# A change to a kernel

A Trainium2 kernel in raw Bass. Each change is traced through the code before it is run; then its result is given, and at the end why.

## The inputs

From the reference program:

~~~python
D_MODEL = 1024
BATCH = 1
SEQ = 512
DEPTH = 1
CTX_LEN = 256
GRID_W = 64
ROPE_THETA = 10000.0
NORM_EPS = 1e-6
Q_BLOCK = 128
A_HEADS = 4
A_HEAD_DIM = 64
A_WIDTH = A_HEADS * 2 * A_HEAD_DIM
B_HEADS = 8
B_NOPE = 64
B_ROPE = 32
B_VDIM = 64
B_Q_RANK = 256
B_KV_RANK = 128
B_WIDTH = B_HEADS * B_VDIM
MIX_WIDTH = A_WIDTH + B_WIDTH
IN_WIDTH = 3 * A_WIDTH + B_Q_RANK + B_KV_RANK + B_ROPE
SPLIT_POINTS = (A_WIDTH, 2 * A_WIDTH, 3 * A_WIDTH, 3 * A_WIDTH + B_Q_RANK,
                3 * A_WIDTH + B_Q_RANK + B_KV_RANK)
FFN_HIDDEN = -(-8 * D_MODEL // (3 * 256)) * 256
DEPTH_2 = 2
HEAD_DIM = 64
A_HEADS_2 = 8
A_KV_HEADS = 2
NB_KH_MAX = 8
NB_KW = 16
C_HEADS = 16
C_KV_HEADS = 2
C_WINDOW = 128
D_FF = 2816
CONV_W = 3
LN_EPS = 1e-5
RMS_EPS = 1e-6
NEG = -1e30
DN_ALPHA = (2 * DEPTH_2) ** 0.25
DN_BETA = (8 * DEPTH_2) ** -0.25
N_EVEN = (DEPTH_2 + 1) // 2
N_ODD = DEPTH_2 // 2
A_Q = A_HEADS_2 * HEAD_DIM
A_KV = A_KV_HEADS * HEAD_DIM
B_W = B_HEADS * HEAD_DIM
def setup_inputs(seed=0):
    out = dict(first_inputs(seed))
    for name, value in second_inputs(seed + 1).items():
        if name != "x":
            out[name + "_2"] = value
    return out
def setup_inputs(seed=0):
    import zlib
    import numpy as np
    out = dict(_drawn_inputs(seed))
    spreads = {}
    factors = {'b_ada': 4.52,
     'q_a_norm': 8.0,
     'kv_a_norm': 8.0,
     'w_q_up': 2.722,
     'diff_lambda': 4.334,
     'diff_subln': 6.333,
     'ctx_2': 5.414,
     'ada_b_2': 5.933,
     'ev_q_gain_2': 8.0,
     'ev_k_gain_2': 8.0,
     'ev_rpb_2': 8.0,
     'od_sink_2': 8.0,
     'ffn_conv_b_2': 8.0}
    for name, (base, spread) in spreads.items():
        noise = np.random.default_rng([zlib.crc32(name.encode()), seed]).standard_normal(out[name].shape)
        drawn = base * np.exp(spread * noise) if base else spread * noise
        out[name] = __import__('jax').numpy.asarray(drawn.astype(out[name].dtype))
    for name, factor in factors.items():
        out[name] = (out[name] * factor).astype(out[name].dtype)
    return out
~~~

## The kernel

This version passes the check below. Parts that the changes do not touch are left out, as marked.

~~~python
import math
from contextlib import ExitStack
import numpy as np
import concourse.bass as bass
from concourse import mybir
F32 = mybir.dt.float32
F32R = mybir.dt.float32r
ALU = mybir.AluOpType
ACT = mybir.ActivationFunctionType
AX = mybir.AxisListType
P = 128
D = 1024
NT = 6
FH = 2816
NEG = -1e30
# ... lines 16 to 32 left out
KK = {}
# ... lines 34 to 36 left out
    KK[_name] = (_n, _n + _w)
    _n += _w
NCON = _n
class Sig:
    def __init__(self, sem, unit):
        self.sem, self.unit, self.n, self.at, self.counting = sem, unit, 0, {}, True
    def up(self, key=0):
        self.n += self.unit
        self.at[key] = self.n
        return self.sem, self.unit
    def __call__(self, key=0):
# ... lines 48 to 51 left out
    def wait_ge(self, sem, value):
        if value > self.had.get(sem.name, 0):
            self.had[sem.name] = value
            self.e.wait_ge(sem, value)
class Count:
    def wait_ge(self, *a, **k):
        return self
# ... lines 59 to 77 left out
class Kit:
    def __init__(self, nc, t, out, ctx):
# ... lines 80 to 84 left out
        self.X = sb("X", 6144)
        self.STG = sb("STG", 4096)
        self.HTL, self.HTH, self.PW = [None] * 3, [], []
        for L in (1, 2):
# ... lines 89 to 92 left out
        self.LOW = sb("LOW", 2048)
# ... lines 94 to 96 left out
        self.CON = sb("CON", NCON)
# ... lines 98 to 101 left out
        self.PS = ctx.enter_context(nc.psum_tensor("PS", [P, 8, 512], F32))
        self.att, self.split_att, self.ff = [], [], []
        for L in range(3):
# ... lines 105 to 129 left out
            self.ff.append(F)
        self.sigs = []
        def sig(name, unit=1):
            s = Sig(ctx.enter_context(nc.semaphore(name)), unit)
            self.sigs.append(s)
            return s
        def sigs(name, n, unit=16):
            return [sig(f"{name}{i}", unit) for i in range(n)]
        self.col_in, self.con_in, self.row_in = (sig(f"{n}_in", 16) for n in ("col", "con", "row"))
# ... lines 139 to 144 stand in the diff
        self.pe_ada = sig("pe_ada")
        self.pe_xt = sig("pe_xt")
        self.pe_half = sig("pe_half")
        self.pe_proj = sig("pe_proj")
# ... lines 149 to 170 left out
        self.dv_bank = sig("dv_bank")
        self.dv_turned = sig("dv_turned")
        self.dv_bias = sig("dv_bias")
        self.dv_max = sig("dv_max")
# ... lines 175 to 197 left out
        self.ac_plain = sig("ac_plain")
# ... lines 199 to 201 left out
        self.ac_out = sig("ac_out")
# ... lines 203 to 211 left out
        self.pl_table = sig("pl_table")
# ... lines 213 to 223 left out
    def rows(self, name):
        return self.ROWS[:, RR[name][0]:RR[name][1]]
    def con(self, name):
        return self.CON[:, KK[name][0]:KK[name][1]]
    def x(self, tt):
        return self.X[:, tt * 1024:(tt + 1) * 1024]
# ... lines 230 to 232 left out
    def ps(self, key):
        return self.PS[:, self.bank.get(key, 0), :]
# ... lines 235 to 237 left out
    def part(self, j, u):
# ... lines 239 to 245 left out
    def weights_free(self, L, pi, h):
# ... lines 247 to 250 left out
        last = ups_of(L - 1)[-1]
        return [self.pe_up((L - 1, last, len(GROUPS[L - 1]) - 1, 1))] if h == 0 else self.ends(("ff", L - 1))
# ... lines 253 to 255 left out
            v = RB[:, 4096 * h:4096 * h + 2048], RB[:, 4096 * h + 2048:4096 * h + 4096]
        else:
            v = (HT[:, 0:2048], HT[:, 2048:4096]) if h == 0 else (HT[:, 4096:6144], REG[:, 10240:12288])
        return [x.rearrange("p (a b) -> p a b", a=4) for x in v]
# ... lines 260 to 265 stand in the diff
    def latents(self):
        return (self.LOW[:, 0:1024].rearrange("p (c t) -> p c t", c=2), self.LOW[:, 1024:1792],
                self.LOW[:, 1792:1984].rearrange("p (c t) -> p c t", c=6))
    def reg(self, L, a, b, c=None):
        v = self.att[L]["REG"][:, a:b]
        return v if c is None else v.rearrange("p (c t) -> p c t", c=c)
    def small(self, kind, i, j=0, n=1):
        a = {"att": (0, 4, 16), "rms": (64, 4, 6), "ln": (88, 17, 6), "head": (190, 24, 2), "sub": (88, 48, 1),
             "b": (190, 6, 8), "lam": (250, 2, 1)}[kind]
        o = a[0] + a[1] * (i % a[2]) + j
        return self.SM[:, o:o + n]
# ... lines 277 to 288 left out
        for part in ("HH", "HL"):
# ... lines 290 to 331 left out
    def result(self, name, q):
        return self.ps(("out", name, q))[:, 0:P] if name == "B" else self.PS[:, self.result_bank(name, q), 384:512]
# ... lines 334 to 357 left out
CHUNKS = [WIDE, NARROW, WIDE]
PLAN = [ffn_plan(c) for c in CHUNKS]
GROUPS = [[(0, LAT)], [(0, LAT), (1, CTX)], [(0, LAT)]]
# ... lines 361 to 385 left out
def sync_program(k, e, w):
# ... lines 387 to 440 left out
    def neighbourhood(hp):
        for h in (2 * hp, 2 * hp + 1):
            if hp == 1:
                w.wait_ge(*k.pe_score((1, 23)))
# ... lines 445 to 451 stand in the diff
        free[h] = [k.dv_plo((0, 0, h, 1))]
    free[1] = [k.pe_shift("first")]
    for j in range(2):
        for u in range(4):
            if (j, u) == (1, 3):
                first(0)
            e.dma_start(k.part(j, u), wk(t["w_ada"], 2 * u, 2, 1024 * j, 1024)).then_inc(*k.part_in[4 * j + u].up())
    first(1)
# ... lines 460 to 469 left out
    for L in (1, 2):
# ... lines 471 to 480 left out
def tensor_program(k, e, w):
# ... lines 482 to 491 left out
    def ada(first, last):
        for i in range(first, last):
# ... lines 494 to 496 left out
            for v in vecs(i):
                a = k.ACC[:, v * 1024:(v + 1) * 1024]
                w.wait_ge(*k.con_in())
# ... lines 500 to 517 left out
    def turn_x(L, vec, tts, cs=range(8)):
        w.wait_ge(*k.con_in())
# ... lines 520 to 538 left out
    def turn(L, u, kind, tt):
        base = scratch(L, u)
        if kind == "b":
            if tt >= 2:
                w.wait_ge(*k.ac_plain((L, u, "cq")))
# ... lines 544 to 548 left out
            w.wait_ge(*k.ac_plain((L, u, "ckv")))
            b = take(("turn", L, u))
            e.transpose(PS[:, b, 0:P], k.X[:, base + 512:base + 640], ident).then_inc(*k.pe_turn.up((L, u)))
# ... lines 552 to 602 left out
    class Att:
# ... lines 604 to 609 left out
        def score(self, mm):
            n = self.n
            S = k.scores(self.name, n)
# ... lines 613 to 651 left out
    class PairAtt:
# ... lines 653 to 657 left out
        def score_pair(self, p, mms):
# ... lines 659 to 661 left out
            S = [k.scores(self.name, n) for n in (2 * p, 2 * p + 1)]
# ... lines 663 to 686 left out
        def out_one(self, i, v):
# ... lines 688 to 690 left out
            for c in range(6):
                m = e.matmul(k.result(self.name, i), pt[:, c * P:(c + 1) * P], v(c), start=c == 0, stop=c == 5)
            m.then_inc(*k.pe_out.up((self.name, i)))
            freed[b] = [k.ac_out((self.name, i))]
# ... lines 695 to 700 stand in the diff
                for j in range(2):
                    m = e.matmul(k.result(self.name, p)[64 * j:64 * j + 64, :], vs[j](c),
                                 self.turned_p(2 * p + j)[:, c * P:(c + 1) * P], start=c == 0, stop=c == nkt - 1)
            m.then_inc(*k.pe_out.up((self.name, p)))
            freed[b] = [k.ac_out((self.name, p))]
    def full_mm(l, kt):
        return [(0, 512, l, kt[:, 0:512]), (512, 256, l, kt[:, 512:768])]
    def packed_pairs(a, items):
        def turned(n):
            a.turn(n, n % 4, items[n // 2]["nkt"], k.dv_p((a.name, n)))
        def result(p):
            a.out_pair(p, items[p]["v"], items[p]["nkt"])
        for p, it in enumerate(items):
# ... lines 714 to 743 left out
    def w_out(L, bg):
        for x in (k.dv_end, k.ac_end, k.pl_end):
            w.wait_ge(*x(("att", L)))
# ... lines 747 to 763 left out
    def ffn(L, bg):
        F, plan, chunks, groups = k.ff[L], PLAN[L], CHUNKS[L], GROUPS[L]
        HH, HL = k.halves(L)
        for gi, (vec, tts) in enumerate(groups):
# ... lines 768 to 774 left out
        def up(pi, gi, wh, wl):
            T = len(groups[gi][1]) * P
            def three(b, j, c, first, last):
                h_, l_ = wh[:, c, j * P:(j + 1) * P], wl[:, c, j * P:(j + 1) * P]
                e.matmul(PS[:, b, 0:T], h_, HH[gi][:, c, :], start=first, stop=False)
                e.matmul(PS[:, b, 0:T], h_, HL[gi][:, c, :], start=False, stop=False)
                return e.matmul(PS[:, b, 0:T], l_, HH[gi][:, c, :], start=False, stop=last)
            if pi == 0:
                bs = [take(("up", L, pi, gi, j)) for j in range(2)]
                for c in range(8):
                    w.wait_ge(*k.dv_lo(("fx", L, gi, c)))
                    w.wait_ge(*k.dv_wlo((L, pi, c // 4)))
                    for j in range(2):
                        m = three(bs[j], j, c, c == 0, c == 7)
                        if c == 7:
                            m.then_inc(*k.pe_up.up((L, pi, gi, j)))
            else:
                bs = []
                for j in range(2):
                    bs.append(take(("up", L, pi, gi, j)))
                    for c in range(8):
                        w.wait_ge(*k.dv_wlo((L, pi, c // 4)))
                        m = three(bs[j], j, c, c == 0, c == 7)
                    m.then_inc(*k.pe_up.up((L, pi, gi, j)))
            if L == 0:
                freed[bs[0]], freed[bs[1]] = [k.ac_y((L, pi, gi))], [k.dv_y((L, pi, gi))]
            else:
                freed[bs[0]], freed[bs[1]] = [k.dv_y((L, pi, gi, 0))], [k.dv_y((L, pi, gi, 1))]
        def down(pi, gi, tt, b, c, units, us):
# ... lines 804 to 807 left out
            for i in units:
                w.wait_ge(*k.dv_lo((L, made_at[us[0] + c + i], gi)))
                ah, al = AH[:, c + i, s], AL[:, c + i, s]
                first, last = c + i == 0, c + i == len(us) - 1
# ... lines 812 to 856 left out
    def rows(j):
        w.wait_ge(*k.ac_cs())
        for kk in range(8):
# ... lines 860 to 865 left out
            if (j, kk) == (0, 1):
                m.then_inc(*k.pe_shift.up("first"))
    def columns(j):
        bs = [take(("shift", j, h)) for h in range(2)]
        w.wait_ge(*k.con_in())
# ... lines 871 to 896 left out
        h, tt = i // 4, LAT[i % 4]
# ... lines 898 to 912 left out
    def turn_up(g, i, kind):
        n = 10 * g + i
        w.wait_ge(*(k.pl_rope(("up", n)) if kind == "qup" else k.pl_kr(("up", n))))
        w.wait_ge(*(k.ac_plain(("up", n)) if kind == "qup" else k.dv_bank(("up", n))))
# ... lines 917 to 959 left out
    w.wait_ge(*k.ac_plain(("up", 19)))
    a = Att("B", 3)
    items = []
    for g in range(2):
        QB, KB, VB = b_views(k, g)
# ... lines 965 to 971 left out
    e.drain().then_inc(*k.pe_end.up(("att", 0)))
# ... lines 973 to 977 left out
    for L in (1, 2):
# ... lines 979 to 985 left out
        e.drain().then_inc(*k.pe_end.up(("att", L)))
# ... lines 987 to 1030 left out
def turned_to(k, L, u):
    _, pi, kind, tt = UNITS[L][u]
    at, lat = slice(tt * P, (tt + 1) * P), slice((tt - 2) * P, (tt - 1) * P)
# ... lines 1034 to 1040 left out
    return k.reg(2, 0, 4096, 8)[:, 4 * (pi - 1):4 * pi, lat], 0.125
def value_view(k, L, kind):
    if L == 0:
        return k.reg(0, 5120, 8192, 6)
    if L == 1:
        return k.reg(1, 3840, 4608, 6) if kind == "kva" else k.reg(1, 10752, 13824, 6)
    return k.reg(2, 4864, 5632, 6)
def b_views(k, g):
    base, R = 6656 * g, k.att[0]["REG"]
    return (R[0:96, base:base + 2048].rearrange("p (c t) -> p c t", c=4),
            R[0:96, base + 2048:base + 5120].rearrange("p (c t) -> p c t", c=4), k.reg(0, base + 5120, base + 6656, 6))
# ... lines 1052 to 1057 stand in the diff
            for tt in ALL:
                mm, vs = [], []
                for h in ((hp, hp + 4) if part == 0 else (2 * hp, 2 * hp + 1)):
# ... lines 1061 to 1073 stand in the diff
def layer2_items(k):
    QA, KA, VA = k.reg(2, 0, 4096, 8), k.reg(2, 4096, 4864), k.reg(2, 4864, 5632, 6)
    out = []
    for hp in range(8):
        for tt in LAT:
# ... lines 1079 to 1081 left out
            nk = 256 + P * len(near)
            mms = []
            for s in range(2):
                q, kt = QA[64 * s:64 * s + 64, hp, i0 * P:(i0 + 1) * P], KA[64 * s:64 * s + 64, :]
# ... lines 1086 to 1088 left out
            vs = [lambda i, s=s, lo=lo: VA[:, i if i < 2 else i + lo, s * 64:(s + 1) * 64] for s in range(2)]
# ... lines 1090 to 1092 left out
def layer0_items(k):
    out = []
    for g in range(2):
        QB, KB, VB = b_views(k, g)
        for hp in range(2):
            for tt in LAT:
                hs = (2 * hp, 2 * hp + 1)
                mm = []
                for h in hs:
                    q, kt = QB[:, h, (tt - 2) * P:(tt - 1) * P], KB[:, h, :]
# ... lines 1103 to 1108 left out
def bias_place(h):
    return 13824 + h % 4 * 896 if h % 4 < 2 else (h % 4 - 2) * 896
# ... lines 1111 to 1115 left out
def residuals(L):
    tts = [tt for _, ts in GROUPS[L] for tt in ts]
    last = len(CHUNKS[L]) - 1
    return [(g, h, tt) for g in range(last) for h in range(2) for tt in tts] + [(last, h, tt) for tt in tts for h in range(2)]
def added_by_dve(L, g, tt):
    last = GROUPS[L][-1][1][-1]
# ... lines 1122 to 1136 left out
def vector_program(k, e, w):
    PS, X = k.PS, k.X
    def ada(first, last):
        for i in range(first, last):
            layer, j, _ = ADA[i]
            for c in range(8):
                raw = k.ADAW[:, c % 2 * 1024:(c % 2 + 1) * 1024]
                for v in vecs(i):
                    a, col = k.ACC[:, v * 1024:(v + 1) * 1024], (16 if layer else 0) + v * 8 + c
                    w.wait_ge(*k.ada_landed(i, c))
                    w.wait_ge(*k.ac_cs())
                    if c == 0:
                        if ada_before(i, v) is not None:
                            w.wait_ge(*k.pe_ada((ada_before(i, v), v)))
                        e.tensor_scalar(a, raw, k.CS[:, col:col + 1], None, ALU.mult).then_inc(*k.dv_ada.up((i, c, v)))
# ... lines 1152 to 1158 left out
            for v in vecs(i):
# ... lines 1160 to 1165 left out
                else:
# ... lines 1167 to 1174 left out
                    sh, sc, g, b = k.mod(layer, v, 2), k.mod(layer, v, 3), *(k.cols("lg", 16 * layer - 16 + 8 * x, 8) for x in range(2))
                    w.wait_ge(*k.dv_fold((layer, v, 0)))
                    e.tensor_tensor(k.mod(0, 1, 2), sc, b, ALU.mult).then_inc(*k.dv_fold.up((layer, v, 1)))
                    w.wait_ge(*k.dv_fold((layer, v, 1)))
                    e.tensor_tensor(sh, sh, k.mod(0, 1, 2), ALU.add).then_inc(*k.dv_fold.up((layer, v, 2)))
                    e.tensor_tensor(sc, sc, g, ALU.mult).then_inc(*k.dv_mod.up((layer, v, j)))
# ... lines 1181 to 1189 left out
    def turn_x(L, vec, tts):
        off, n = tts[0] * P, len(tts) * P
        sh, sc = k.mod(L, vec, 0), k.mod(L, vec, 1)
        hh, hl = k.ht(L)
        def low(c):
            w.wait_ge(*k.ac_hth((L, vec, c)))
            e.tensor_tensor(hl[:, c, off:off + n], k.turn_place(L, c, n), hh[:, c, off:off + n].bitcast(F32),
                            ALU.subtract).then_inc(*k.dv_htl.up((L, vec, c)))
        for c in range(8):
            if c % 2:
                w.wait_ge(*k.pe_xt((L, vec, c)))
                w.wait_ge(*k.dv_mod((L, vec, 0)))
                w.wait_ge(*k.dv_mod((L, vec, 1)))
                if c >= 4:
# ... lines 1204 to 1210 stand in the diff
        low(6)
        low(7)
    def split(L, pi, h):
# ... lines 1214 to 1218 left out
        for i, x in enumerate((slice(0, 2 * n), slice(2 * n, 4 * n))):
            w.wait_ge(*k.ac_phi((L, pi, h, i)))
            e.tensor_tensor(lo[:, x], raw[:, x], hi[:, x].bitcast(F32), ALU.subtract).then_inc(*k.dv_plo.up((L, pi, h, i)))
    def rope(key, src, n, cosn, sinn, dim, tt, t1, t2):
# ... lines 1223 to 1229 stand in the diff
            sn2 = sn[:, o:4:2, :].unsqueeze(1).to_broadcast([P, n, 2, q])
            m = e.tensor_tensor(t2v[:, :, o:4:2, :], s4[:, :, 1 - o:4:2, :], sn2, ALU.mult)
        m.then_inc(*k.dv_rope.up(key))
    def head_norm(L, u, src, n, gain, base, width, dst, perm):
        key = (L, u)
        sq, xg = X[:, base + 2 * width:base + 2 * width + 64 * n], X[:, base + 3 * width:base + 3 * width + 64 * n]
        ss, a, r = (k.small("head", u, 8 * i, n) for i in range(3))
        w.wait_ge(*k.ac_sq(key))
        e.tensor_reduce(ss, heads(sq, n), AX.X, ALU.add).then_inc(*k.dv_sum.up(key))
# ... lines 1239 to 1242 left out
        e.tensor_tensor(heads(xg, n), heads(src, n), bc_mid(gain, n), ALU.mult).then_inc(*k.dv_bank.up(key))
        w.wait_ge(*k.dv_bank(key))
# ... lines 1245 to 1271 left out
    def projected(L, u, kind, tt):
        ps, base = k.ps(("proj", L, u)), scratch(L, u)
# ... lines 1274 to 1279 left out
        elif kind == "b":
# ... lines 1281 to 1288 left out
            if tt >= 2:
                for s in scratch_free(k, L, u):
                    w.wait_ge(*s)
                w.wait_ge(*k.ac_plain((L, u, "ckv")))
# ... lines 1293 to 1314 left out
        elif kind in ("kb", "qb") and u % 2:
            for s in scratch_free(k, L, u):
                w.wait_ge(*s)
            e.tensor_copy(X[:, base:base + 512], ps).then_inc(*k.dv_bank.up((L, u)))
        elif kind == "vb" and u % 2:
            e.tensor_copy(value_view(k, L, kind)[:, tt, :], ps).then_inc(*k.dv_bank.up((L, u)))
# ... lines 1321 to 1346 left out
    def largest(name, n, nk):
        e.tensor_reduce(k.small("att", n), k.scores(name, n)[:, 0:nk], AX.X, ALU.max, negate=True).then_inc(*k.dv_max.up((name, n)))
    def lowest(s, table, start, out):
        return e.tensor_tensor_reduce(out=s, in0=s, in1=table, scale=-1.0, scalar=start, op0=ALU.add, op1=ALU.min, accum_out=out)
    def total_inverse(name, n):
        w.wait_ge(*k.ac_exp((name, n)))
        e.reciprocal(k.small("att", n, 2), k.small("att", n, 1)).then_inc(*k.dv_rstd.up((name, n)))
    def normal(name, L, n, nk, n_p):
# ... lines 1355 to 1357 left out
        e.tensor_scalar(p, p, k.small("att", n, 2), None, ALU.mult).then_inc(*k.dv_p.up((name, n)))
# ... lines 1359 to 1369 left out
    def pt_tail(name, L, n, nkt, n_p, n_pt):
# ... lines 1371 to 1376 left out
        e.tensor_copy(k.att[L]["HT"][:, o + 512:o + nkt * P], PS[:, k.turned_banks(name) + 1, 0:nkt * P - 512]).then_inc(*k.dv_ptc.up((name, n)))
# ... lines 1378 to 1383 left out
    def pairs(name, L, bg):
        items = items_of(k, L)
        n = 0
        for p, it in enumerate(items):
# ... lines 1388 to 1398 left out
        normal(name, L, n - 1, items[-1]["nk"], 5)
        for i in (n - 3, n - 2, n - 1):
            pt_tail(name, L, i, items[i // 2]["nkt"], 5, 3)
    def packed_pairs(L):
        items = items_of(k, L)
        for p, it in enumerate(items + [None]):
            for n in (2 * p, 2 * p + 1) if it is not None else ():
                S, j = k.scores(L, n), n % 2
# ... lines 1407 to 1419 stand in the diff
                    e.tensor_copy(S[:, nk:nk + 1], sink).then_inc(*k.dv_bias.up((L, n)))
                    w.wait_ge(*k.dv_bias((L, n)))
                    lowest(S[:, 0:nk], it["table"], sink, low).then_inc(*k.dv_max.up((L, n)))
                else:
                    largest(L, n, it["nk"])
            for n in (2 * p, 2 * p + 1):
                if p:
                    pt_tail(L, L, n - 2, items[p - 1]["nkt"], 4, 4)
                if it is not None:
                    normal(L, L, n, it["nk"], 4)
            if out_split(L, p - 1):
                out_weights_low(L, 0, *out_split(L, p - 1))
    def layer_norm(stage, L, tt, ready):
        key, x = (stage, L, tt), k.x(tt)
        st, ag = k.small("ln", tt, 0, 12), k.small("ln", tt, 12, 2)
        a, r, nb = (k.small("ln", tt, i) for i in (14, 15, 16))
# ... lines 1436 to 1445 left out
        e.tensor_scalar(nb, ag[:, 0:1], r, -1.0, ALU.mult, ALU.mult).then_inc(*k.dv_nb.up(key))
# ... lines 1447 to 1457 left out
    def rms(key, tt, ready, gain=None):
# ... lines 1459 to 1469 left out
    def w_out(L, bg):
# ... lines 1471 to 1476 left out
        def low(i):
# ... lines 1478 to 1492 left out
        for i, tt in enumerate(WOUT_TT[L]):
# ... lines 1494 to 1516 left out
    def ffn(L, bg):
# ... lines 1518 to 1521 left out
        at = {x: i for i, x in enumerate(order)}
# ... lines 1523 to 1565 left out
        for gi, (vec, tts) in enumerate(groups):
            T = len(tts) * P
            sh, sc = k.mod(L, vec, 2), k.mod(L, vec, 3)
# ... lines 1569 to 1571 left out
            def low(c):
# ... lines 1573 to 1602 left out
                    ps = [k.ps(("up", L, pi, gi, j)) for j in range(2)]
# ... lines 1604 to 1648 left out
    for tt in ALL:
# ... lines 1650 to 1654 left out
    e.tensor_reduce(lt, heads(LT, 2), AX.X, ALU.add).then_inc(*k.dv_lam.up("sum"))
# ... lines 1656 to 1675 left out
    def a_tail(i):
# ... lines 1677 to 1680 left out
        e.tensor_copy(k.att[0]["HT"][:, o + 512:o + 768], PS[:, 7, 0:256]).then_inc(*k.dv_ptc.up(("A", i)))
# ... lines 1682 to 1697 left out
    for i, tt in enumerate(LAT):
# ... lines 1699 to 1705 left out
    for i, tt in enumerate(LAT):
        cat = heads(k.x(tt)[:, 0:512], 4)
        e.tensor_tensor(cat, cat, bc_in(sr[:, 4 * i:4 * i + 4], 128), ALU.mult).then_inc(*k.dv_sub.up(("cat", tt)))
    def turned_up(n):
        g, i = n // 10, n % 10
        QB, KB, VB = b_views(k, g)
# ... lines 1712 to 1716 left out
            e.tensor_scalar(QB[:, :, i * P:(i + 1) * P], src, S_B, None, ALU.mult).then_inc(*k.dv_turned.up(("up", n)))
        else:
            e.tensor_copy(KB[:, :, (i - 4) * P:(i - 3) * P], src).then_inc(*k.dv_turned.up(("up", n)))
    w.wait_ge(*k.pe_end("A"))
    for g in range(2):
        for i in range(10):
# ... lines 1723 to 1732 left out
            else:
                e.tensor_copy(ov[:, :, 0:64], ps[:, :, 0:64]).then_inc(*k.dv_bank.up(("up", n)))
        turned_up(n)
    pairs("B", 0, bg)
    e.drain().then_inc(*k.dv_end.up(("att", 0)))
# ... lines 1738 to 1742 left out
    for L in (1, 2):
# ... lines 1744 to 1749 left out
        e.drain().then_inc(*k.dv_end.up(("att", L)))
# ... lines 1751 to 1755 left out
def scalar_program(k, e, w):
    t, PS, X = k.t, k.PS, k.X
    def copy(dst, src, scale=None):
        if scale is None:
            return e.activation(dst, src, ACT.Copy)
        return e.activation(dst, src, ACT.Copy, scale=scale)
# ... lines 1762 to 1764 left out
    def rms(key, tt, square, ready):
        for s in ready:
            w.wait_ge(*s)
        e.activation(square, k.x(tt), ACT.Square, accum_out=k.small("rms", tt, 0)).then_inc(*k.ac_sq.up(key))
        root(key, k.small("rms", tt, 1))
    def layer_norm(stage, L, tt):
        key, x = (stage, L, tt), k.x(tt)
        root(key, k.small("ln", tt, 14))
        w.wait_ge(*k.dv_nb(key))
        e.activation(x, x, ACT.Identity, bias=k.small("ln", tt, 16), scale=k.small("ln", tt, 15)).then_inc(*k.ac_ln.up(key))
    def turn_x(L, vec, tts):
        off, n = tts[0] * P, len(tts) * P
        sh, sc = k.mod(L, vec, 0), k.mod(L, vec, 1)
        hh, _ = k.ht(L)
        def high(c):
            w.wait_ge(*(k.dv_ht((L, vec, c)) if c % 2 else k.ac_ht((L, vec, c))))
            copy(hh[:, c, off:off + n], k.turn_place(L, c, n)).then_inc(*k.ac_hth.up((L, vec, c)))
        for c in range(8):
            if c % 2 == 0:
                w.wait_ge(*k.pe_xt((L, vec, c)))
                w.wait_ge(*k.dv_mod((L, vec, 0)))
                w.wait_ge(*k.dv_mod((L, vec, 1)))
                if c >= 4:
# ... lines 1788 to 1794 stand in the diff
        high(6)
        high(7)
    def split(L, pi, h):
        n = PROJ[L][pi][2]
# ... lines 1799 to 1803 left out
        for i, x in enumerate((slice(0, 2 * n), slice(2 * n, 4 * n))):
            copy(hi[:, x], raw[:, x]).then_inc(*k.ac_phi.up((L, pi, h, i)))
    def turned(L, u, kind, tt):
# ... lines 1807 to 1811 left out
        copy(dst, k.ps(("turn", L, u))[:, 0:nch * P].rearrange("p (c t) -> p c t", c=nch), scale).then_inc(*k.ac_turned.up((L, u)))
    def low_rank(u, name, src, dst, j):
        key = (0, u, name)
# ... lines 1815 to 1818 left out
        copy(dst, src, r).then_inc(*k.ac_plain.up(key))
    def projected(L, u, kind, tt):
        ps, base = k.ps(("proj", L, u)), 0 if kind in ("v", "vb") else scratch(L, u)
# ... lines 1822 to 1825 left out
        if kind == "k":
            if tt < 2:
                copy(X[:, base:base + 512], ps).then_inc(*k.ac_plain.up((L, u)))
        elif kind == "v":
            copy(value_view(k, L, kind)[:, tt, :], ps).then_inc(*k.ac_plain.up((L, u)))
        elif kind == "b":
# ... lines 1832 to 1835 left out
            if tt < 2:
                copy(k.latents()[2][:, tt, :], ps[:, 128:160]).then_inc(*k.ac_plain.up((L, u)))
        elif kind == "qa" or kind == "kva" and L == 1:
            n, width = (8, 512) if kind == "qa" else (2, 128)
            e.activation(X[:, base + 2 * width:base + 3 * width], ps[:, 0:width], ACT.Square).then_inc(*k.ac_sq.up((L, u)))
            root((L, u), k.small("head", u, 8, n))
            if kind == "kva":
                w.wait_ge(*k.dv_bank((L, u)))
                copy(value_view(k, L, kind)[:, tt, :], ps[:, 128:256]).then_inc(*k.ac_plain.up((L, u)))
        elif kind == "kva":
# ... lines 1846 to 1849 left out
            copy(value_view(k, L, kind)[:, tt, :], ps[:, 128:256]).then_inc(*k.ac_plain.up((L, u)))
        elif kind in ("kb", "qb") and u % 2 == 0:
            copy(X[:, base:base + 512], ps).then_inc(*k.ac_plain.up((L, u)))
        elif kind == "vb" and u % 2 == 0:
            copy(value_view(k, L, kind)[:, tt, :], ps).then_inc(*k.ac_plain.up((L, u)))
# ... lines 1855 to 1880 left out
    def power(name, L, n, nk, at, sign=1.0):
        w.wait_ge(*k.dv_max((name, n)))
        e.activation(k.att[L]["HT"][:, at * 768:at * 768 + nk], k.scores(name, n)[:, 0:nk], ACT.Exp, bias=k.small("att", n),
                     scale=sign, accum_out=k.small("att", n, 1)).then_inc(*k.ac_exp.up((name, n)))
    def out_weights_high(L, n, h, i):
# ... lines 1886 to 1890 left out
        copy(hi[:, x, :], k.ring(L, h, 4, 512)[:, x, :]).then_inc(*k.ac_wohi.up((L, n, h, i)))
    def pairs(name, L):
        items = items_of(k, L)
        n_p, n_pt = (5, 3) if L == 0 else (4, 4)
        def pt_head(n):
            o, width = (n_p + n % n_pt) * 768, min(4, items[n // 2]["nkt"]) * P
            w.wait_ge(*k.pe_pt((name, n, 0)))
            if n >= n_pt:
                w.wait_ge(*k.pe_out((name, (n - n_pt) // 2)))
            copy(k.att[L]["HT"][:, o:o + width], PS[:, k.turned_banks(name), 0:width]).then_inc(*k.ac_ptc.up((name, n)))
# ... lines 1901 to 1907 stand in the diff
        if L:
            for p, it in enumerate(items):
                if p:
                    pt_head(2 * p - 2)
                for n in (2 * p, 2 * p + 1):
                    place_free(n)
                    power(name, L, n, it["nk"], n % n_p, -1.0 if it["bias"] or "sink" in it else 1.0)
                    if p >= 2 and n % 2 == 0:
                        result(p - 2)
# ... lines 1917 to 1925 left out
        for p, it in enumerate(items):
# ... lines 1927 to 1941 left out
    def w_out(L):
# ... lines 1943 to 1948 left out
        def high(i):
# ... lines 1950 to 1953 left out
            for h in range(2):
                x = slice(h * 512, h * 512 + 512)
                copy(xh[:, x], k.x(tt)[:, x]).then_inc(*k.ac_xh.up((L, tt, h)))
# ... lines 1957 to 1963 left out
        for i, tt in enumerate(WOUT_TT[L]):
# ... lines 1965 to 1969 left out
    def ffn(L):
# ... lines 1971 to 1973 left out
        def split_up(pi):
# ... lines 1975 to 1981 left out
            for i, x in enumerate((slice(0, half), slice(half, a * b))):
                copy(hi[:, x], raw[:, x]).then_inc(*k.ac_whi.up((L, pi, i)))
        split_up(0)
        for gi, (vec, tts) in enumerate(groups):
            T = len(tts) * P
            sh, sc = k.mod(L, vec, 2), k.mod(L, vec, 3)
            for s in k.ends(("wo" if gi else "att", L)):
                w.wait_ge(*s)
            def high(c):
                w.wait_ge(*(k.dv_y(("fx", L, gi, c)) if c % 2 else k.ac_y(("fx", L, gi, c))))
                copy(HH[gi][:, c, :], F["TMP"][:, c % 4 * 512:c % 4 * 512 + T]).then_inc(*k.ac_hi.up(("fx", L, gi, c)))
            for c in range(8):
                if c % 2 == 0:
# ... lines 1995 to 2001 left out
                    e.activation(F["TMP"][:, c % 4 * 512:c % 4 * 512 + T], k.ps(("fx", L, gi, c))[:, 0:T], ACT.Identity,
                                 bias=sh[:, c:c + 1], scale=sc[:, c:c + 1]).then_inc(*k.ac_y.up(("fx", L, gi, c)))
# ... lines 2004 to 2007 left out
        for pi, q in enumerate(plan):
# ... lines 2009 to 2012 left out
            if q[0] == "up":
                i = ups.index(pi)
                us = chunks[q[1]]
                for gi, (vec, tts) in enumerate(groups):
# ... lines 2017 to 2021 left out
                        ps = k.ps(("up", L, pi, gi, j))[:, 0:T]
# ... lines 2023 to 2039 left out
                    copy(k.acts(L, us)[gi][0][:, q[2] - us[0], :], z).then_inc(*k.ac_hi.up((L, pi, gi)))
# ... lines 2041 to 2048 left out
    for tt in ALL:
        if tt == 2:
            e.dma_start(k.CON[:, :], t["con"]).then_inc(*k.con_in.up())
        src = t["ctx"][tt * P:(tt + 1) * P, :] if tt < 2 else t["x"][(tt - 2) * P:(tt - 1) * P, :]
        e.dma_start(k.x(tt), src).then_inc(*k.x_in[tt].up())
    e.dma_start(k.ROWS[:, :], t["rows"].to_broadcast([P, NROW])).then_inc(*k.row_in.up())
    w.wait_ge(*k.col_in())
    e.activation(k.CS[:, :], k.cols("c", 0, 32), ACT.Silu).then_inc(*k.ac_cs.up())
    for tt in ALL:
# ... lines 2058 to 2062 left out
    for j in range(2):
        w.wait_ge(*k.pe_shift((j, 0)))
        copy(k.ACC[0:2, j * 1024:j * 1024 + 512], k.ps(("row", j, 0))[0:2, :]).then_inc(*k.ac_row.up(j))
# ... lines 2066 to 2068 left out
    def a_head(i):
# ... lines 2070 to 2073 left out
        copy(k.att[0]["HT"][:, o:o + 512], PS[:, 6, :]).then_inc(*k.ac_ptc.up(("A", i)))
    def a_result(i):
        w.wait_ge(*k.pe_out(("A", i)))
        w.wait_ge(*k.dv_rstd(("A", 2 * i)))
        copy(k.x(LAT[i % 4])[:, i // 4 * P:(i // 4 + 1) * P], k.result("A", i),
             k.small("att", 2 * i, 2)).then_inc(*k.ac_out.up(("A", i)))
# ... lines 2080 to 2096 left out
    for i, tt in enumerate(LAT):
        w.wait_ge(*k.ac_out(("A", 12 + i)))
        e.activation(X[:, 512 * i:512 * i + 512], k.x(tt)[:, 0:512], ACT.Square).then_inc(*k.ac_sq.up(("cat", i)))
    root("cat", k.small("sub", 0, 16, 16))
    def turned_up(n):
        g, i = n // 10, n % 10
        QB, KB, VB = b_views(k, g)
# ... lines 2104 to 2107 left out
        if i < 4:
            copy(QB[:, :, i * P:(i + 1) * P], src, S_B).then_inc(*k.ac_turned.up(("up", n)))
        else:
            copy(KB[:, :, (i - 4) * P:(i - 3) * P], src).then_inc(*k.ac_turned.up(("up", n)))
    for tt in LAT:
        w.wait_ge(*k.pe_turn(("cat", tt)))
        w.wait_ge(*k.dv_lam("sub"))
        copy(k.x(tt)[:, 0:512], k.ps(("cat", tt)), k.NLT[:, 1:2]).then_inc(*k.ac_cat.up(tt))
    w.wait_ge(*k.pe_end("A"))
    for g in range(2):
        QB, KB, VB = b_views(k, g)
        for i in range(10):
# ... lines 2120 to 2124 left out
            if i < 4:
                w.wait_ge(*k.dv_rope(("up", n)))
                copy(heads(X[:, o:o + 384], 4)[:, :, 0:64], ps[:, :, 0:64]).then_inc(*k.ac_plain.up(("up", n)))
            else:
                w.wait_ge(*k.dv_bank(("up", n)))
                copy(heads(VB[:, tt, :], 4), ps[:, :, 64:128]).then_inc(*k.ac_plain.up(("up", n)))
        turned_up(n)
    pairs("B", 0)
    e.drain().then_inc(*k.ac_end.up(("att", 0)))
# ... lines 2134 to 2137 left out
    for L in (1, 2):
# ... lines 2139 to 2143 left out
        for tt in ALL if L == 1 else LAT:
            w.wait_ge(*k.spilled[tt](L))
        pairs(L, L)
        e.drain().then_inc(*k.ac_end.up(("att", L)))
# ... lines 2148 to 2151 left out
def gpsimd_program(k, e, w):
    t, X = k.t, k.X
# ... lines 2154 to 2183 left out
        elif kind in ("qa", "q2"):
# ... lines 2185 to 2196 left out
    def windows():
        w.wait_ge(*k.con_in())
        w.wait_ge(*k.row_in())
        for nk, parts in ((640, {0: None, 256: "mlo", 384: None, 512: "mhi"}), (512, {0: None, 384: "mhi"})):
# ... lines 2201 to 2206 left out
        e.tensor_scalar(k.sinks(), k.rows("sink"), -1.0, None, ALU.mult).then_inc(*k.pl_table.up("window"))
    def gains(stage, L):
        at = k.ln_gain(stage, L)
# ... lines 2210 to 2222 left out
    def w_out(L, blocks):
# ... lines 2224 to 2226 left out
        def low(i):
# ... lines 2228 to 2239 left out
        for i, tt in enumerate(WOUT_TT[L]):
# ... lines 2241 to 2256 left out
        for i, tt in enumerate(LAT):
# ... lines 2258 to 2267 left out
    def ffn(L):
        F, plan, chunks, groups = k.ff[L], PLAN[L], CHUNKS[L], GROUPS[L]
        ups, at = ups_of(L), {x: i for i, x in enumerate(residuals(L))}
        n_ys = 4
        for s in k.ends(("wo", L)):
            w.wait_ge(*s)
# ... lines 2274 to 2279 stand in the diff
            w.wait_ge(*k.pe_xt(("f", 0, 0, 7)))
            for tt in LAT:
                w.wait_ge(*k.spilled[tt](0))
# ... lines 2283 to 2336 left out
    w.wait_ge(*k.ac_plain((0, 7)))
# ... lines 2338 to 2346 left out
            e.tensor_copy(ov[:, :, 64:96], bc_mid(KR[:, i - 4, :], 4)).then_inc(*k.pl_kr.up(("up", n)))
    step(blocks, 8)
    e.drain().then_inc(*k.pl_end.up(("att", 0)))
# ... lines 2350 to 2353 left out
    for L in (1, 2):
        for s in k.ends(("ff", L - 1)):
            w.wait_ge(*s)
        for tt in ALL if L == 1 else LAT:
            w.wait_ge(*k.x_ready(L, tt))
            e.dma_start(t["spill"][tt], k.x(tt)).then_inc(*k.spilled[tt].up(L))
        if L == 2:
            windows()
        project(L)
# ... lines 2363 to 2368 stand in the diff
        step(blocks, 2)
        e.drain().then_inc(*k.pl_end.up(("att", L)))
        w_out(L, blocks)
        e.drain().then_inc(*k.pl_end.up(("wo", L)))
# ... lines 2373 to 2376 left out
def build(nc, t, out):
    ctx = ExitStack()
# ... lines 2379 to 2400 left out
def constants():
    con = np.zeros((P, NCON), np.float32)
    def put(name, v):
        con[:, KK[name][0]:KK[name][1]] = np.asarray(v, np.float32).reshape(P, -1)
    put("ident", np.eye(P))
    put("ones", np.ones((P, P)))
    i = np.arange(P)
    put("mlo", np.where(i[None, :] >= i[:, None], 0.0, NEG))
    put("mhi", np.where(i[None, :] <= i[:, None], 0.0, NEG))
    tok = np.arange(512)
    row, col = (tok // 64).astype(np.float32), (tok % 64).astype(np.float32)
    def tables(q):
        inv = np.float32(10000.0) ** (-np.arange(q, dtype=np.float32) / np.float32(q))
        ar, ac = row[:, None] * inv[None], col[:, None] * inv[None]
        ang = np.concatenate([ar, ar, ac, ac], -1).astype(np.float32)
        sgn = np.concatenate([-np.ones(q), np.ones(q)] * 2)
        c = np.cos(ang).astype(np.float32)
        s = (np.sin(ang) * sgn[None]).astype(np.float32)
        lay = lambda a: a.reshape(4, P, 4 * q).transpose(1, 0, 2)
        return lay(c), lay(s)
    c, s = tables(16)
    put("cos", c)
    put("sin", s)
    c, s = tables(8)
    put("cosb", c)
    put("sinb", s)
    return con
def up_blocks(w):
# ... lines 2429 to 2443 stand in the diff
    a = {k: np.asarray(v) for k, v in inputs.items()}
    f = np.float32
    def colv(v):
        return v.reshape(-1, P).T
    cols = np.concatenate(
        [colv(a["c"][0]), colv(a["c_ctx"]), colv(a["c_2"][0]), colv(a["c_ctx_2"]), colv(a["q_a_norm"][0]),
         colv(a["kv_a_norm"][0]), colv(a["diff_subln"][0]), colv(a["ffn_conv_w_2"].reshape(-1)),
         colv(a["ffn_conv_b_2"].reshape(-1)), colv(a["b_ada"][0]), colv(a["ada_b_2"].reshape(-1))]
        + [colv(a[n].reshape(4, D)[i]) for i in (0, 2) for n in ("ln_g_2", "ln_b_2")], axis=1)
    rows = np.concatenate([a["diff_lambda"].reshape(-1), a["ev_q_gain_2"][0], a["ev_k_gain_2"][0], a["od_sink_2"][0]])
    evo = a["ev_w_out_2"][0]
    evo = np.concatenate([evo[:512].reshape(2, 4, 64, D).transpose(1, 0, 2, 3).reshape(512, D), evo[512:]])
    odo = a["od_w_out_2"][0].reshape(2, 8, 64, D).transpose(1, 0, 2, 3).reshape(D, D)
    odw = a["od_w_in_2"][0]
    odq = odw[:, :1024].reshape(1024, 2, 2, 4, 64).transpose(0, 2, 1, 3, 4).reshape(1024, 1024)
# ... lines 2459 to 2464 stand in the diff
        "w_ffn_out": a["w_ffn_out"][0], "final_norm": a["final_norm"][None],
        "ln_g": a["ln_g_2"].reshape(4, 1, D), "ln_b": a["ln_b_2"].reshape(4, 1, D),
        "ev_w_in": a["ev_w_in_2"][0], "ev_w_out": evo, "od_w_in": odw, "od_w_out": odo,
# ... lines 2468 to 2472 left out
    for name, v in feed.items():
        v = np.ascontiguousarray(v)
# ... lines 2475 to 2481 left out
~~~

## The check

Each version is built for the chip and then run in the instruction-level simulator with its race detector on. The run must end, and the outputs must be finite and agree with the reference within bounds. A version can fail by a data race, a semaphore race, a deadlock, NaN or inf, wrong values, a read of memory that it has not written, or a refusal by the build. The simulator fills memory that was never written with NaN and refuses most reads of bytes that still belong to an earlier tile.

## Change 1, to the kernel above

~~~diff
--- before.py
+++ after.py
@@ -139,6 +139,7 @@
         self.x_in, self.ring_in, self.ada_in, self.gate_in = sigs("x_in", 6), sigs("ring_in", 6), sigs("ada_in", 2), sigs("gate_in", 4)
         self.row_block_in = sigs("row_block_in", 2)
         self.part_in = sigs("part_in", 8)
+        self.rope_in = sig("rope_in", 16)
         self.old_in, self.spilled, self.lg_in, self.nb_in = sigs("old_in", 6), sigs("spilled", 6), sigs("lg_in", 2), sigs("nb_in", 4)
         self.out_st = sigs("out_st", 4)
         self.pe_shift = sig("pe_shift")
@@ -260,6 +261,24 @@
     def out_parts(self, L, i):
         tt = WOUT_TT[L][i]
         return self.split_att[L]["REG"][:, i % 2 * 1024:i % 2 * 1024 + 1024], self.XL[:, tt * 1024:(tt + 1) * 1024]
+    def turned_in(self, L, vec, c, n):
+        v = self.turn_place(L, c, n)
+        return v.rearrange("p (c r) -> p r c", r=8) if (L, vec) == (1, 0) else v
+    def turned_from(self, L, vec, c, n):
+        v = self.ps(("xt", L, vec, c))[:, 0:n]
+        return v.rearrange("p (r c) -> p r c", r=8) if (L, vec) == (1, 0) else v
+    def rope_table(self, L):
+        return self.rope_in(L) if L else self.con_in()
+    def attended(self, L, it):
+        x = slice(it["col"] * P, (it["col"] + 1) * P)
+        if L != 1 or it["tt"] < 2:
+            return self.x(it["tt"])[:, x]
+        i = it["tt"] - 2
+        v = self.X[:, 2048:6144].rearrange("p (j w) -> p j w", j=4)[:, :, x]
+        return v.rearrange("p j (r c) -> p j r c", r=2)[:, :, :, 16 * i:16 * i + 16]
+    def attention_out(self, L, p, it):
+        v = self.result(L, p)
+        return v if L != 1 or it["tt"] < 2 else v.rearrange("p (c j r) -> p j r c", j=4, r=2)
     def turn_place(self, L, c, n):
         o = (5120, 11776, 5632)[L] + c % 4 * 512
         return self.reg(L, o, o + n)
@@ -445,7 +464,7 @@
             elif hp > 1:
                 w.wait_ge(*k.dv_max((1, 2 * (24 + 6 * (hp - 2) + 5) + h % 2)))
             o = bias_place(h)
-            e.dma_start(k.reg(1, o, o + 896), t["nb"][h]).then_inc(*k.nb_in[h % 4].up(h))
+            e.dma_start(k.reg(1, o, o + 768), t["nb"][h]).then_inc(*k.nb_in[h % 4].up(h))
     def first(h):
         kind, c0, n, _ = PROJ[0][0]
         load(0, h, (0, 0), wk(t[W_IN[0]], 4 * h, 4, c0, n), 4, n)
@@ -695,6 +714,8 @@
         def out_pair(self, p, vs, nkt):
             b = k.result_bank(self.name, p)
             self.free(b)
+            if self.name == 1:
+                w.wait_ge(*k.pl_table(("values", 3, 64)))
             for j in range(2):
                 self.copied(2 * p + j, nkt)
             for c in range(nkt):
@@ -1052,6 +1073,7 @@
 def layer1_items(k):
     QA, KA, VA = k.reg(1, 0, 3072, 4), k.reg(1, 3072, 3840), k.reg(1, 3840, 4608, 6)
     QB, KB, VB = k.reg(1, 4608, 7680, 4), k.reg(1, 7680, 10752, 4), k.reg(1, 10752, 13824, 6)
+    VC = k.LOW[:, 512:1536].rearrange("p (c t) -> p c t", c=2)
     out = []
     for part in range(2):
         for hp in range(4):
@@ -1061,13 +1083,23 @@
                     s, c = (h // 4, h % 4) if part == 0 else (h % 2, h // 2)
                     q = (QA if part == 0 else QB)[64 * s:64 * s + 64, c, tt * P:(tt + 1) * P]
                     kt = KA[64 * s:64 * s + 64, :] if part == 0 else KB[64 * s:64 * s + 64, c, :]
-                    mm.append([(0, 512, q, kt[:, 0:512]), (512, 256, q, kt[:, 512:768])] if tt >= 2 else
-                              [(0, 256, q, kt[:, 0:256])])
+                    ctx = [(0, 256, q, kt[:, 0:256])]
+                    if tt < 2:
+                        mm.append(ctx)
+                    elif part == 0:
+                        mm.append([(0, 512, q, kt[:, 0:512]), (512, 256, q, kt[:, 512:768])])
+                    elif tt in (2, 5):
+                        mm.append(ctx + [(256, 256, q, kt[:, 256:512] if tt == 2 else kt[:, 512:768])])
+                    else:
+                        mm.append(ctx + [(256, 64, q, kt[:, (tt + 1) * P:(tt + 1) * P + 64]), (320, 64, q, kt[:, tt * P - 64:tt * P]),
+                                         (384, P, q, kt[:, tt * P:(tt + 1) * P])])
                     if part == 0:
                         vs.append(lambda i, s=s: VA[:, i, s * 64:(s + 1) * 64])
+                    elif tt in (3, 4):
+                        vs.append(lambda i, h=h, tt=tt: (VB[:, i] if i < 2 else VC[:, tt - 3] if i == 2 else VB[:, tt])[:, h * 64:(h + 1) * 64])
                     else:
-                        vs.append(lambda i, h=h: VB[:, i, h * 64:(h + 1) * 64])
-                nk = 768 if tt >= 2 else 256
+                        vs.append(lambda i, h=h, tt=tt: VB[:, i if i < 2 or tt < 5 else i + 2, h * 64:(h + 1) * 64])
+                nk = (768, 512)[part] if tt >= 2 else 256
                 out.append({"mm": mm, "v": vs, "nk": nk, "nkt": nk // P, "tt": tt, "col": 4 * part + hp,
                             "bias": [2 * hp, 2 * hp + 1] if part and tt >= 2 else None})
     return out
@@ -1204,7 +1236,7 @@
                     w.wait_ge(*k.dv_htl((L, vec, c - 4)))
                 elif vec != int(L != 2):
                     w.wait_ge(*k.dv_htl((L, 1 - vec, c + 4)))
-                e.tensor_scalar(k.turn_place(L, c, n), k.ps(("xt", L, vec, c))[:, 0:n], sc[:, c:c + 1], sh[:, c:c + 1],
+                e.tensor_scalar(k.turned_in(L, vec, c, n), k.turned_from(L, vec, c, n), sc[:, c:c + 1], sh[:, c:c + 1],
                                 ALU.mult, ALU.add).then_inc(*k.dv_ht.up((L, vec, c)))
             if c >= 2:
                 low(c - 2)
@@ -1223,7 +1255,7 @@
         q = dim // 4
         cs, sn = k.con(cosn)[:, (tt - 2) * dim:(tt - 1) * dim], k.con(sinn)[:, (tt - 2) * dim:(tt - 1) * dim]
         sn = sn.rearrange("p (f g) -> p f g", f=4)
-        w.wait_ge(*k.con_in())
+        w.wait_ge(*k.rope_table(key[0] if key[0] in (1, 2) else 0))
         e.tensor_tensor(heads(t1, n), src, bc_mid(cs, n), ALU.mult)
         t2v, s4 = t2.rearrange("p (h f g) -> p h f g", h=n, f=4), src.rearrange("p h (f g) -> p h f g", f=4)
         for o in range(2):
@@ -1407,13 +1439,13 @@
                 w.wait_ge(*k.pe_score((L, p)))
                 low = k.small("att", n)
                 if it["bias"]:
-                    h, y0, first = it["bias"][j], 6 - 2 * (it["tt"] - 2), k.small("att", n, 3)
-                    o = bias_place(h) + 64 * y0
+                    h, first = it["bias"][j], k.small("att", n, 3)
+                    o = bias_place(h) + 256 * (0, 1, 1, 2)[it["tt"] - 2]
                     w.wait_ge(*k.pl_table("zero"))
                     lowest(S[:, 0:256], k.LOW[:, 0:256], -NEG, first).then_inc(*k.dv_bias.up((L, n)))
                     w.wait_ge(*k.dv_bias((L, n)))
                     w.wait_ge(*k.nb_in[h % 4](h))
-                    lowest(S[:, 256:768], k.reg(1, o, o + 512), first, low).then_inc(*k.dv_max.up((L, n)))
+                    lowest(S[:, 256:512], k.reg(1, o, o + 256), first, low).then_inc(*k.dv_max.up((L, n)))
                 elif "sink" in it:
                     nk, sink = it["nkt"] * P, k.sinks()[:, it["sink"][j]:it["sink"][j] + 1]
                     w.wait_ge(*k.pl_table("window"))
@@ -1788,7 +1820,7 @@
                     w.wait_ge(*k.dv_htl((L, vec, c - 4)))
                 elif vec != int(L != 2):
                     w.wait_ge(*k.dv_htl((L, 1 - vec, c + 4)))
-                e.activation(k.turn_place(L, c, n), k.ps(("xt", L, vec, c))[:, 0:n], ACT.Identity, bias=sh[:, c:c + 1],
+                e.activation(k.turned_in(L, vec, c, n), k.turned_from(L, vec, c, n), ACT.Identity, bias=sh[:, c:c + 1],
                              scale=sc[:, c:c + 1]).then_inc(*k.ac_ht.up((L, vec, c)))
             if c >= 2:
                 high(c - 2)
@@ -1901,7 +1933,10 @@
         def result(p):
             it = items[p]
             w.wait_ge(*k.pe_out((name, p)))
-            copy(k.x(it["tt"])[:, it["col"] * P:(it["col"] + 1) * P], k.result(name, p)).then_inc(*k.ac_out.up((name, p)))
+            if L == 0:
+                copy(k.x(it["tt"])[:, it["col"] * P:(it["col"] + 1) * P], k.result(name, p)).then_inc(*k.ac_out.up((name, p)))
+            else:
+                copy(k.attended(L, it), k.attention_out(L, p, it)).then_inc(*k.ac_out.up((name, p)))
         def place_free(n):
             if n >= n_p:
                 w.wait_ge(*k.pe_pt((name, n - n_p, int(items[(n - n_p) // 2]["nkt"] > 4))))
@@ -2274,6 +2309,8 @@
         if L != 1:
             gains("f", L)
         if L < 2:
+            a, b = KK["cos"][0], KK["sin"][1]
+            e.dma_start(k.CON[:, a:b], t["rope1"] if L == 0 else t["con"][:, a:b]).then_inc(*k.rope_in.up(L + 1))
             for v in range(2 if L == 0 else 1):
                 gate_bias(L + 1, 2, v, [])
         if L == 0:
@@ -2363,6 +2400,15 @@
         w.wait_ge(*k.pe_proj((L, UNITS[L][-1][0])))
         if L == 1:
             e.memset(k.LOW[:, 0:256], 0.0).then_inc(*k.pl_table.up("zero"))
+            w.wait_ge(*k.ac_plain((1, 28)))
+            w.wait_ge(*k.dv_bank((1, 29)))
+            VB = value_view(k, 1, "vb")
+            last = "zero"
+            for i in range(2):
+                for r, tt in ((slice(0, 64), i + 4), (slice(64, P), i + 2)):
+                    w.wait_ge(*k.pl_table(last))
+                    last = ("values", tt, r.start)
+                    e.tensor_copy(k.LOW[r, 512 + 512 * i:1024 + 512 * i], VB[r, tt, :]).then_inc(*k.pl_table.up(last))
         for v in range(2 if L == 1 else 1):
             gate_bias(L, 5, v, [])
         blocks = row_blocks(10, 11) if L == 1 else iter(())
@@ -2429,15 +2475,21 @@
     w = w.reshape(8, P, 2, 22, P).transpose(3, 1, 0, 2, 4)
     return w.reshape(22, P, 8, 2 * P)
 def bias_tables(rpb):
-    col, x = np.arange(64)[:, None], np.arange(64)[None]
-    first = np.clip(col - 8, 0, 48)
-    inside = (x >= first) & (x < first + 16)
-    d = np.clip(x - col + 15, 0, 30)
-    out = np.empty((8, 2, 64, 14, 64), rpb.dtype)
-    for r in range(2):
-        rows = rpb[:, 1 - r:15 - r][:, :, d].transpose(0, 2, 1, 3)
-        out[:, r] = np.where(inside[None, :, None, :], rows, np.asarray(NEG, rpb.dtype))
-    return out.reshape(8, P, 896)
+    out = np.empty((8, P, 3, 256), rpb.dtype)
+    i = np.arange(P)
+    for n, (tile, pieces) in enumerate(((0, (0, 128)), (1, (256, 64, 128)), (3, (256, 384)))):
+        keys = np.concatenate([a + np.arange(64 if n == 1 and a != 128 else 128) for a in pieces])
+        qc, qr = 16 * tile + i[:, None] // 8, i[:, None] % 8
+        kc, kr = keys[None] // 8, keys[None] % 8
+        first = np.clip(qc - 8, 0, 48)
+        inside = (kc >= first) & (kc < first + 16)
+        v = rpb[:, kr - qr + 7, np.clip(kc - qc + 15, 0, 30)]
+        out[:, :, n] = np.where(inside[None], v, np.asarray(NEG, rpb.dtype))
+    return out.reshape(8, P, 768)
+def rope_by_column(con):
+    a, b = KK["cos"][0], KK["sin"][1]
+    v = con[:, a:b].reshape(P, 2, 4, 64).transpose(1, 2, 0, 3).reshape(2, 8, 64, 64)
+    return v.transpose(0, 2, 1, 3).reshape(2, 4, P, 64).transpose(2, 0, 1, 3).reshape(P, b - a)
 def kernel(**inputs):
     import concourse.bacc as bacc
     from concourse.bass_utils import run_bass_kernel_spmd as run
@@ -2459,6 +2511,7 @@
     odw = np.concatenate([odq, odw[:, 1024:]], axis=1)
     feed = {
         "x": a["x"][0], "ctx": a["ctx"][0], "ctx2": a["ctx_2"][0], "cols": cols, "rows": rows[None], "con": constants(),
+        "rope1": rope_by_column(constants()),
         "nb": bias_tables(a["ev_rpb_2"][0]), "w_ada": a["w_ada"][0], "b_ada": a["b_ada"], "w_ada1": a["ada_w_2"][0], "w_ada2": a["ada_w_2"][1],
         "b_ada1": a["ada_b_2"][0:1], "b_ada2": a["ada_b_2"][1:2], "w_in": a["w_in"][0], "w_q_up": a["w_q_up"][0],
         "w_kv_up": a["w_kv_up"][0], "w_out": a["w_out"][0], "w_up0": up_blocks(a["w_ffn_in"][0]),
~~~

### Trace

1. Hunks in order.
 - A new DMA semaphore `rope_in`.
 - View helpers `turned_in`, `turned_from`, `rope_table`, `attended`, `attention_out`.
 - The `nb` DMA shrinks from 896 to 768 columns.
 - PE `out_pair` waits on `pl_table(("values", 3, 64))` when the name is 1.
 - `layer1_items`: new score pieces, new value choices, nk 512 for part 1, and `VC` in LOW[512:1536].
 - `turn_x` on DVE and ACT goes through the views.
 - DVE `rope` waits on `rope_table`.
 - DVE bias reads 256 columns.
 - ACT `result` writes through `attended`.
 - Pool `ffn` reloads the CON rope columns; Pool layer 1 fills `VC`.
 - Host: `bias_tables`, `rope_by_column`, feed entry `rope1`.

2. Token order. For (L, vec) = (1, 0), n = 512. The source view "p (r c)" with r=8 gives token 64r+c. The destination "p (c r) -> p r c" puts it at 8c+r. Both shapes are [128, 8, 64]. The PSUM read stays in one bank, and the SBUF write covers the same 512 words as before. `high` copies and `low` subtracts the contiguous place, so both see the new order, behind `ac_ht`/`dv_ht` and `ac_hth`. Latents tile i therefore holds columns 16i to 16i+15, all eight rows.

3. Bias windows. Is any allowed key absent from the 256 kept?
 - Tile 0: queries 0..15, first ≤ 7, last key column 22, token 183; pieces 0 and 128 hold 0..255.
 - Tile 1: first 8..23, columns 8..38, tokens 64..311; pieces 256..319, 64..127, 128..255 hold them all.
 - Tile 2: first 24..39, columns 24..54, tokens 192..439; the same pieces shifted by 128, with no clipping active (39 < 48).
 - Tile 3: first 40..48, columns 40..63; pieces 256..511.
 
 The grid has eight rows, so no row mask is needed, and the old table had none.

4. Bias values. The old row was 1-r + (6-2·tile) + kr, that is kr - qr + 7; the new index is `kr - qr + 7`, range 0..14. The column index matches too. The index arrays broadcast to [128, 256], filling `out[:, :, n]` of (8, 128, 256). The reshape to 768 matches the DMA of 768. DVE reads o + 256·(0,1,1,2), at most offset 768, so every word read was loaded under `nb_in`.

5. Score pieces against the tables. kt has 256 context columns first.
 - tt=3: kt[512:576] = latents 256..319, kt[320:384] = 64..127, kt[384:512] = 128..255.
 - tt=4: kt[640:704] = 384..447, kt[448:512] = 192..255, kt[512:640] = 256..383.
 - tt=2: latents 0..255. tt=5: kt[512:768] = latents 256..511.
 
 Each order equals that of its table. Offsets 256, 320 and 384 end at 512, inside one bank. The pieces use disjoint columns and none accumulates after another's clear, so cleared written bits do no damage. The body of `score_pair` is left out; layer 2 also hands it piece lists.

6. Values. For tt=3, chunk 2 needs latents 256..319 on partitions 0..63 and 64..127 on 64..127. Pool's loop, i=0: rows 0:64 from VB tile 4 (latents 256..319), rows 64:128 from tile 2 (latents 64..127). i=1: tile 5 rows 0:64 (384..447), tile 3 rows 64:128 (192..255). Both fit. Chunk 3 is VB[:, tt]. tt=5 uses i+2, tiles 4 and 5; tt=2 uses tiles 2 and 3. Partitions never move across lanes, and Pool touches only SBUF.

7. Are the VB bytes written before Pool reads? Six tiles for each of qa, kva and three B kinds give units 0..29. Even `vb` units increment `ac_plain`, odd ones `dv_bank`; the waits name 28 and 29, the last of each. The UNITS order is left out, but this numbering fits it. ACT and DVE are FIFO, so the earlier units are covered. The last key made is ("values", 3, 64), the one PE waits for. Pool's four copies are chained by waits and cumulative counts. PE's wait needs only projection work that PE issued earlier, so no cycle appears.

8. LOW[512:1536] lifetime. The write follows `pe_proj` of the last unit and the end of the previous ffn. Printed users of LOW in layer 1 are the zero table at 0:256 only; layer 0's latents are finished. The bodies of `out_weights_low` and `gate_bias` are left out, so nothing printed shows a clash. On dtype, `lowest` reads LOW without a bitcast, as it does REG, which fits VB and VC sharing float32.

9. nkt falls from 6 to 4 in part 1. `pt_head` copies min(4, 4)·128 = 512 columns; `place_free` picks pe_pt index int(4 > 4) = 0. Does the tail path handle exactly 4? Layer 2's `nk = 256 + P * len(near)` gives 512 for edge tiles, through the same functions. Sync's dv_max key still names the last item of the head pair, 24+6(hp-2)+5.

10. Output scatter. The result holds head dimensions on partitions and 128 queries free, index 8c + row, row = 2j + r. The source view "p (c j r) -> p j r c" is [128, 4, 2, 16]. The destination is X tile j, column block `col`, word 64r + 16i + c: original token 128j + 64r + 16i + c, correct. The operand has three free dimensions and steps partitions only in dim 0. The first latent item now writes x(5) as well as x(2). Is the spill done? ACT waits `spilled[tt](L)` for every tt before `pairs`. Projection scratch in X is consumed by PE transposes; PE's program order and `pe_out` put them before the copy. The later reader, `w_out`, is behind the ends of "att".

11. Rope tables. Pool's DMA overwrites CON from cos to sin after `k.ends(("wo", L))`, hence after DVE's layer-L products. Layer 1 waits rope_in(1) = 16, layer 2 waits 32. The second DMA is issued after the drains that follow DVE's first wait, so no mixed count can meet 16. Layer 0 and key "up" still select `con_in`. The host permutation reshapes (2, 8, 64, 64), swaps row and column, and returns tile·128 + p = 8·col + row: right. The width must be 512, which holds if cos and sin adjoin; that list is left out. Does Pool read the table too, without the new wait? The printed `rope` makes both products on DVE, which leaves an add elsewhere; Pool's lines are left out.

12. Layer 2 gets the original columns back from t["con"], and its x is in original order because `attended` unpermutes. Context tiles take the unpermuted branch everywhere. Full attention in part 0 is unaffected by a shared order of keys and values.

13. No fault follows from the printed lines. The riskiest access is PE's read of VC in LOW, closed by `w.wait_ge(*k.pl_table(("values", 3, 64)))`. Next is the scatter into all four X tiles, closed by the spill waits. What remains open is hidden use of LOW or of the rope tables on Pool. The forecast is a pass.

Verdict before the run: it passes the check (chance of passing: 80 in 100).

### Result

The version passed the check.

## Why change 1 passed

A near version failed with a data race:

~~~text
RaceCondition: Serialization hazard (Pool instruction with Q7 core 4 writing SBUF partitions 64-79 then Pool instruction with Q7 core 0 writing SBUF partitions 64-79): the earlier instruction is Pool instruction #134 and engine Pool is only synchronized with Pool instructions through #133 when the current instruction issues; two Q7 cores both reading, or both writing, the same 16 SBUF partitions at the same time can corrupt data and hang the Pool engine (seen on trn2 hardware). Make the Pool engine wait for the earlier instruction's completion before it issues the current one.
Earlier instruction:
[cut]
~~~

From that version to this one:

~~~diff
--- before.py
+++ after.py
@@ -716,5 +716,5 @@
             self.free(b)
             if self.name == 1:
-                w.wait_ge(*k.pl_table("values"))
+                w.wait_ge(*k.pl_table(("values", 3, 64)))
             for j in range(2):
                 self.copied(2 * p + j, nkt)
@@ -2404,9 +2404,10 @@
             w.wait_ge(*k.dv_bank((1, 29)))
             VB = value_view(k, 1, "vb")
+            last = "zero"
             for i in range(2):
-                c = k.LOW[:, 512 + 512 * i:1024 + 512 * i]
-                e.tensor_copy(c[0:64, :], VB[0:64, i + 4, :])
-                m = e.tensor_copy(c[64:128, :], VB[64:128, i + 2, :])
-            m.then_inc(*k.pl_table.up("values"))
+                for r, tt in ((slice(0, 64), i + 4), (slice(64, P), i + 2)):
+                    w.wait_ge(*k.pl_table(last))
+                    last = ("values", tt, r.start)
+                    e.tensor_copy(k.LOW[r, 512 + 512 * i:1024 + 512 * i], VB[r, tt, :]).then_inc(*k.pl_table.up(last))
         for v in range(2 if L == 1 else 1):
             gate_bias(L, 5, v, [])
~~~

The easiest place to break is the Pool fill of the reordered values. Each block uses two half copies, on partitions 0 to 63 and 64 to 127. Q7 cores are counted from an operand's start partition, so in a copy that starts at 64, core 0 serves partitions 64-79; in a full-height instruction, core 4 serves them.

The near version issues `e.tensor_copy(c[64:128, :], VB[64:128, i + 2, :])` with no wait on the memset or on any earlier copy; its only new waits before the copies are on `ac_plain` and `dv_bank`. Its message reports core 4 writing partitions 64-79 in #134, then core 0 writing the same partitions, with Pool synchronized only through #133. The instruction just before the copies is `e.memset(k.LOW[:, 0:256], 0.0)`. It is full height, so the pair is likely the memset and the first upper-half copy. Their columns are disjoint: the rule, taken from the message, concerns cores and partitions, not shared bytes.

In the passing version `last = "zero"` and `w.wait_ge(*k.pl_table(last))` make Pool wait for the memset before the first copy, and each later copy waits for the one before. The copy's own increment supplies the signal.

PE reads the result behind `("values", 3, 64)`, the last of the four keys. The map, the biases, the score pieces and the value blocks follow one token order.

On a chip. No chip run of this version is shown, and a pass in the simulator leaves that open.

The trace in hindsight. The forecast was right. Step 7 comes nearest: it sees that the four copies are "chained by waits" and that PE waits for the last, but uses this only for data readiness. It does not ask which Q7 core serves partitions 64-79 when a copy starts at 64, or that the preceding full-height memset uses core 4. Step 13 likewise names PE's read, not the Pool pair.

Steps 5, 8, 9 and 11 rested on left-out lines: `score_pair`, other users of LOW, the tail copy and Pool's use of the rope tables. The pass settles these for the checker.

To carry over. When a change adds Pool copies that start at a partition other than 0, work out each Q7 core's partitions from the start partition, and check that a Pool wait for the earlier instruction's completion, or an explicit drain on Pool, stands between the copy and any earlier Pool instruction in which a different core serves those partitions, both reading or both writing them, even if the columns are disjoint.
